# A change to a kernel

A Trainium2 kernel in Tile. Each change is traced through the code before it is run; then its result is given, and at the end why.

## The inputs

From the reference program:

~~~python
D_MODEL = 1024
BATCH = 1
SEQ = 2048
DEPTH = 1
PLE_DIM = 256
GM_HEADS = 8
GM_HEAD_DIM = 64
GM_WIDTH = GM_HEADS * GM_HEAD_DIM
GM_CHUNK = 128
ML_HEADS = 4
ML_HEAD_DIM = 128
ML_WIDTH = ML_HEADS * ML_HEAD_DIM
ML_CHUNK = 128
QK_CONV = 4
FFN_CONV = 3
D_FF = 2816
D_MIX = GM_WIDTH + ML_WIDTH
IN_COLS = 2 * GM_WIDTH + 4 * ML_WIDTH + 2 * ML_HEADS
EPS = 1e-6
kernel_name = "hymba_style_gmlp_mlstm_hybrid"
_first_inputs = setup_inputs
_narrow_inputs = setup_inputs
~~~

The reference program's inputs, by name, type and shape:

~~~text
x: float32 [1, 2048, 1024]
p: float32 [1, 1, 2048, 256]
g_mix: float32 [1, 1024]
w_in: float32 [1, 1024, 3080]
gm_ln_g: float32 [1, 512]
gm_ln_b: float32 [1, 512]
gm_ws: float32 [1, 8, 128, 128]
gm_bs: float32 [1, 8, 128]
ml_conv_w: float32 [1, 4, 1024]
ml_conv_b: float32 [1, 1024]
ml_b_i: float32 [1, 4]
ml_b_f: float32 [1, 4]
ml_norm_g: float32 [1, 512]
w_out: float32 [1, 1024, 1024]
g_ffn: float32 [1, 1024]
w_up: float32 [1, 1024, 5632]
ffn_conv_w: float32 [1, 3, 5632]
ffn_conv_b: float32 [1, 5632]
w_down: float32 [1, 2816, 1024]
g_ple: float32 [1, 1024]
w_ple_gate: float32 [1, 1024, 1024]
w_ple: float32 [1, 256, 1024]
g_final: float32 [1024]
~~~

## The kernel

This version passes the check below. Parts that the changes do not touch are left out, as marked.

~~~python
from contextlib import ExitStack
import numpy as np
import concourse.bass as bass
import concourse.tile as tile
from concourse import mybir
from concourse._compat import with_exitstack
F32 = mybir.dt.float32
F32R = mybir.dt.float32r
AF = mybir.ActivationFunctionType
ALU = mybir.AluOpType
PSUM = bass.MemoryType.PSUM
P = 128
SEQ = 2048
D = 1024
KD = D // P
TB = 512
NB = SEQ // TB
TH = 1024
NH = SEQ // TH
DFF = 2816
NJ = DFF // P
NHEAD = 4
DH = 128
# ... lines 24 to 30 stand in the diff
C_FW, C_FB = 72, 204
C_LNG, C_LNB, C_NG, C_GB = 248, 252, 256, 260
NCOL = 268
@with_exitstack
def trunk_kernel(ctx: ExitStack, tc: tile.TileContext, xT, pT, w_u, w_qk, w_v0, w_v1,
                 w_out, w_up, w_down, w_pg, w_pe, cols, bsB, wsT, out):
    nc = tc.nc
# ... lines 38 to 44 stand in the diff
    hpool = mx.enter_context(tc.tile_pool(name="hpool", bufs=2))
    xpool = mx.enter_context(tc.tile_pool(name="xpool", bufs=2))
    pacc = mx.enter_context(tc.tile_pool(name="pacc", bufs=5, space=PSUM))
    pm = mx.enter_context(tc.tile_pool(name="pm", bufs=3, space=PSUM))
# ... lines 49 to 59 stand in the diff
        lo = hpool.tile([P, KD, TB], F32R, tag="hl", name=nm + "l")
# ... lines 61 to 67 stand in the diff
    def c1(i):
        return col[:, i:i + 1]
    warm = const.tile([P, 1], F32, name="warm")
    V.memset(warm, 0.0)
    A.activation(warm, warm, AF.Copy)
    ones = const.tile([P, P], F32, name="ones")
    G.memset(ones, 1.0)
    ident = const.tile([P, P], F32, name="ident")
    G.affine_select(ident, ones, [[1, P]], ALU.is_equal, 0.0, base=0, channel_multiplier=-1)
    tri = const.tile([P, P], F32, name="tri")
    G.affine_select(tri, ones, [[1, P]], ALU.is_ge, 0.0, base=0, channel_multiplier=-1)
# ... lines 79 to 81 left out
    G.memset(mhalf, -0.5)
    one = const.tile([P, 1], F32, name="one")
    G.memset(one, 1.0)
    def wsplit(src, n, eng=None, leng=None):
        st = wpool.tile([P, 1024], F32, tag="wst", name="wst")
        DMA.dma_start(st[:, :n], src)
        hi = wpool.tile([P, 1024], F32R, tag="whi", name="whi")
        if eng is None:
            A.activation(hi[:, :n], st[:, :n], AF.Copy)
# ... lines 91 to 97 stand in the diff
        if late:
            for i, (wh, wl, mh, ml) in enumerate(pairs):
                PE.matmul(ps, wh, mh, start=(i == 0), stop=False)
                PE.matmul(ps, wh, ml, start=False, stop=False)
            for i, (wh, wl, mh, ml) in enumerate(pairs):
                PE.matmul(ps, wl, mh, start=False, stop=(i == n - 1))
            return
        for i, (wh, wl, mh, ml) in enumerate(pairs):
# ... lines 106 to 108 left out
    def wide(ps, w, h, order=range(KD), late=True):
        mm3(ps, [(w[0][:, k * 128:(k + 1) * 128], w[1][:, k * 128:(k + 1) * 128], h[0][:, k, :], h[1][:, k, :])
                 for k in order], late)
    class SumSq:
        def __init__(self, pool, tag, bufs, eng, n=TB):
            self.pool, self.tag, self.bufs, self.eng, self.n, self.a = pool, tag, bufs, eng, n, None
        def t(self, nm, dt=F32):
            return self.pool.tile([P, self.n], dt, tag=self.tag, name=nm, bufs=self.bufs)
        def add(self, x):
            s = self.t("sq")
            A.activation(s, x, AF.Square)
            if self.a is not None:
                self.eng.tensor_tensor(s, self.a, s, ALU.add)
            self.a = s
        def st1(self):
            self.sh = self.t("sh", F32R)
            V.tensor_copy(self.sh, self.a)
            self.sl = self.t("sl", F32R)
            V.tensor_tensor(self.sl, self.a, self.sh.bitcast(F32), ALU.subtract)
        def st2(self):
            self.st2a(rpool.tile([P, CPB], F32, tag="nr", name="nr")[:, :self.n // 128])
            self.st2b()
        def st2a(self, r):
            mp = pmt()[:, :self.n]
            nt = self.n // 128
            PE.matmul(mp, onesr, self.sh, start=True, stop=False)
            PE.matmul(mp, onesr, self.sl, start=False, stop=True)
            junk = self.t("junk")
            for c in range(nt):
                V.scalar_tensor_tensor(junk[:, c * 128:(c + 1) * 128], mp[:, c * 128:(c + 1) * 128], 1.0, ident, ALU.mult, ALU.mult,
                                       accum_out=r[:, c:c + 1])
            V.tensor_scalar(r, r, 1.0 / D, EPS, ALU.mult, ALU.add)
            G.tensor_tensor(r, r, mhalf[:, :nt], ALU.pow)
            self.r = r
        def st2b(self):
            r, nt = self.r, self.n // 128
            self.dg = [self.t("dg", F32R), self.t("dg", F32R)]
            rh = rpool.tile([P, CPB], F32R, tag="nrh", name="nrh")[:, :nt]
            V.tensor_copy(rh, r)
            rl = rpool.tile([P, CPB], F32R, tag="nrl", name="nrl")[:, :nt]
            V.tensor_tensor(rl, r, rh.bitcast(F32), ALU.subtract)
            idb = ident.rearrange("p (o t) -> p o t", o=1).broadcast_to([P, nt, 128])
            for v, dg in zip((rh, rl), self.dg):
                V.tensor_tensor(dg.rearrange("p (c t) -> p c t", t=128), idb,
                                v.bitcast(F32).rearrange("p (c o) -> p c o", o=1).broadcast_to([P, nt, 128]),
                                ALU.mult)
        def st3(self):
            bp = pmt()[:, :self.n]
            PE.matmul(bp, onesr, self.dg[0], start=True, stop=False)
            PE.matmul(bp, onesr, self.dg[1], start=False, stop=True)
            self.rB = rpool.tile([P, TB], F32, tag="rB", name="rB")[:, :self.n]
            A.activation(self.rB, bp, AF.Copy)
    def ysplit(x, gcol, k, h):
        A.activation(h[0][:, k, :], x, AF.Copy, scale=c1(gcol + k))
        V.scalar_tensor_tensor(h[1][:, k, :], x, c1(gcol + k), h[0][:, k, :].bitcast(F32), ALU.mult, ALU.subtract)
    def stream(src, fn):
        for k in range(0, KD, 2):
            xs = xpool.tile([P, 2, TB], F32, tag="xs", name="xs")
# ... lines 167 to 172 stand in the diff
        sm = mx.enter_context(tc.tile_pool(name="msmall", bufs=2))
        def tt(nm, dt=F32):
            return tp.tile([P, TB], dt, tag="t", name=nm, bufs=NT)
        def mssq():
            return SumSq(tp, "t", NT, V)
        h = hpair("h")
        nq = mssq()
        for k0, k1 in ((0, 1), (1, 2), (2, 4), (4, 6), (6, 8)):
            xs = xpool.tile([P, 2, TB], F32, tag="xs", name="xs")
            DMA.dma_start(xs[:, 0:k1 - k0, :], xT[0, :, k0:k1, :])
            for k in range(k0, k1):
                ysplit(xs[:, k - k0, :], C_GMIX, k, h)
                nq.add(xs[:, k - k0, :])
            if k0 == 0:
                w_first = wsplit(w_v0[0], 2 * GW[0], V, V)
        nq.st1()
        ws = big.tile([P, 8, 128], F32, name="ws")
        bias = big.tile([P, 4, 128], F32, name="bias")
        def gmlp_setup():
            DMA.dma_start(ws, wsT)
            G.affine_select(ws, ws, [[0, 8], [1, 128]], ALU.is_ge, 0.0, base=0, channel_multiplier=-1)
            bs_t = tt("bst")
            DMA.dma_start(bs_t, bsB)
# ... lines 196 to 208 left out
        late = tt("late")[:, 0:P]
# ... lines 210 to 236 left out
        for b in range(NB):
# ... lines 238 to 241 left out
            raw = b == 0
            def rc(t):
                return nq.r[:, t:t + 1] if raw else 1.0
            def tok_group(g, hooks=()):
                n = GW[g]
                hooks = dict(hooks)
# ... lines 248 to 276 left out
            rB = nq.rB
# ... lines 278 to 289 left out
            ex = sm.tile([P, 4, CPB, 4], F32, tag="ex", name="ex")
# ... lines 291 to 308 left out
            def chain3():
                mrh = tp.tile([P, CPB, 129], F32R, tag="mrh", name="mrh", bufs=1)
                mrl = tp.tile([P, CPB, 129], F32R, tag="mrl", name="mrl", bufs=1)
                V.tensor_copy(mrh, mr)
                V.tensor_tensor(mrl, mr, mrh.bitcast(F32), ALU.subtract)
# ... lines 314 to 325 left out
                for hd in range(NHEAD):
# ... lines 327 to 331 left out
                              start=False, stop=True)
                    V.tensor_copy(mend[:, 1, :, hd], mbv[:, :, 127])
                    for c in range(CPB):
                        A.activation(wD[hd][:, c, :], mbv[:, c, :], AF.Exp, scale=-1.0, bias=gc[:, c, hd:hd + 1])
                V.tensor_tensor(ex[:, 1], gc, mend[:, 1], ALU.subtract)
                V.tensor_tensor(ex[:, 2], mend[:, 0], mend[:, 1], ALU.subtract)
                V.tensor_tensor(ex[:, 3], mend[:, 0], mcs, ALU.subtract)
# ... lines 339 to 345 stand in the diff
            ps = tok_group(1, {0: [chain1], 1: [chain2], 2: [chain3]} | ({3: [pend[0].st2]} if b else {}))
            for t in range(CPB):
                evac(gv[:, t, 0:256], ps[t][:, 128:384], t)
                evac(vm1[:, t, 3, 0:128], ps[t][:, 0:128], t)
            ps = tok_group(2, ({2: [nx.st2]} if b + 1 < NB else {}) | ({1: [pend[0].st3]} if b else {}))
            mu = sm.tile([P, CPB, 2], F32, tag="mu", name="mu")
            for t in range(CPB):
# ... lines 353 to 360 left out
            V.tensor_scalar(lrs, mu[:, :, 1], EPS, None, ALU.add)
            G.tensor_tensor(lrs, lrs, mhalf, ALU.pow)
            for t in range(CPB):
                V.tensor_scalar(gv[:, t, :], gv[:, t, :], mu[:, t, 0:1], lrs[:, t:t + 1], ALU.subtract, ALU.mult)
# ... lines 365 to 382 left out
            def qk_tile(j, between=None):
                w = wsplit(w_qk[j], 1024)
                ps = acc()
                got = None
                if between is None:
                    wide(ps, w, h)
                else:
                    got = between(parts(ps, w, h))
                u = tp.tile([P, TB + 3], F32, tag="ub", name="ub")
# ... lines 392 to 507 left out
            def out_first(d):
                w = wsplit(w_out[d], 1024)
                ps = acc()
                def some(ks):
                    for k in ks:
                        c = slice(k * 128, (k + 1) * 128)
# ... lines 514 to 517 left out
            first = [out_first(d) for d in range(2)]
            f0, f1 = first[0][1], first[1][1]
# ... lines 520 to 522 left out
            for _, f in first:
                f((7,))
            if b + 1 < NB:
                hn = hpair("h")
                def split(k, x):
                    f = tt("hf")
                    V.scalar_tensor_tensor(f, x, c1(C_GMIX + k), nx.rB, ALU.mult, ALU.mult)
# ... lines 530 to 536 stand in the diff
                else:
                    w = wsplit(w_out[d], 1024)
                    ps = acc()
                    wide(ps, w, cat, (4, 5, 6, 0, 1, 2, 3, 7))
                xr = tp.tile([P, TB], F32, tag="xr", name="xr")
# ... lines 542 to 879 stand in the diff
                V.tensor_tensor(gs, gs, pp, ALU.mult)
                V.tensor_tensor(x, x, gs, ALU.add)
                f = self.fins[si]
                f.add(x)
                if len(self.segs) > 1:
                    tc.keep_in_program_order(A.activation(x, x, AF.Copy, scale=c1(C_GFIN + d)))
                if d == KD - 1:
# ... lines 887 to 893 stand in the diff
                    for si, (lo, hi) in enumerate(segs):
# ... lines 895 to 904 stand in the diff
                        last.append((d, si, ps))
                        while len(last) > lag and t > 1:
                            self.out_tile(*last.pop(0))
                        if len(segs) > 1 and (d, si) == (KD - 2, 1):
                            self.fins[0].st2()
                for o in last:
                    self.out_tile(*o)
                return self.fins
        def emit_out(o, fin):
            for k in range(KD):
                x = o.x[k]
                V.scalar_tensor_tensor(x, x, c1(C_GFIN + k), fin.rB, ALU.mult, ALU.mult)
                DMA.dma_start(out[o.i, :, k, :], x)
        def emit_half(o, fin, lo, hi, pool):
            for k in (pool + tuple(k for k in range(KD) if k not in pool)):
# ... lines 920 to 938 stand in the diff
                hooks[1] = [fin.st2]
                hooks[3] = [fin.st3, done]
            if b + 1 < NB:
                hooks.setdefault(4, []).append(n3[b + 1].st2b)
                hooks.setdefault(5, []).extend([n3[b + 1].st3, ple[b + 1].start_p, lambda b=b: ple[b + 1].start(range(4))])
                fin, = ple[b].run(hooks)
                ple[b + 1].start(range(4, KD))
                continue
            cut = (0, TB // 2, TB)
            fa, fb = ple[b].run(hooks, cut)
            fa.st3()
            fb.st2()
            emit_half(ple[b], fa, 0, TB // 2, (0, 4))
            fb.st3()
            emit_half(ple[b], fb, TB // 2, TB, (2,))
def _pack(x, p, g_mix, w_in, gm_ln_g, gm_ln_b, gm_ws, gm_bs, ml_conv_w, ml_conv_b, ml_b_i, ml_b_f, ml_norm_g,
          w_out, g_ffn, w_up, ffn_conv_w, ffn_conv_b, w_down, g_ple, w_ple_gate, w_ple, g_final):
    A_ = np.asarray
    def tiles(w):
        k, n = w.shape
        return w.reshape(k // P, P, n // P, P).transpose(2, 1, 0, 3).reshape(n // P, P, (k // P) * P)
    def pc(v):
        return A_(v).reshape(-1, P).T
    x, p, w_in = A_(x)[0], A_(p)[0, 0], A_(w_in)[0]
    xT = x.reshape(NB, TB, KD, P).transpose(0, 3, 2, 1)
    pT = p.reshape(NB, TB, 2, P).transpose(0, 3, 2, 1)
    wu, wv, wqk = w_in[:, 0:512], w_in[:, 512:1024], w_in[:, 1024:2048]
    wvm, wo, wg = w_in[:, 2048:2560], w_in[:, 2560:3072], w_in[:, 3072:3080]
# ... lines 967 to 978 left out
    d = dict(xT=xT, pT=pT, w_u=tiles(wu), w_qk=tiles(wqk), w_v0=v0, w_v1=v1, w_out=tiles(A_(w_out)[0]),
             w_up=tiles(A_(w_up)[0]), w_down=A_(w_down)[0].reshape(NJ, P, D), w_pg=tiles(A_(w_ple_gate)[0]),
             w_pe=A_(w_ple)[0].reshape(2, P, D), cols=cols, bsB=bsB, wsT=wsT)
# ... lines 982 to 995 left out
~~~

## The check

Each version is built for the chip and then run in the instruction-level simulator with its race detector on. The run must end, and the outputs must be finite and agree with the reference within bounds. A version can fail by a data race, a semaphore race, a deadlock, NaN or inf, wrong values, a read of memory that it has not written, or a refusal by the build. The simulator fills memory that was never written with NaN and refuses most reads of bytes that still belong to an earlier tile. Tile gives a tile its slot at its first write; tiles of one tag take their slots in the order in which the code first writes them, while other ready work may be reordered; a deadlock over slots is found when the kernel is built.

## Change 1, to the kernel above

~~~diff
--- before.py
+++ after.py
@@ -24,7 +24,7 @@
 CPB = TB // 128
 EPS = 1e-6
 NQ, NT = 5, 8
-SLOTS = {"k": 28, "r": 4, "w": 6, "x": 7, "l": 9, "m": 13}
+SLOTS = {"k": (28, 1024), "r": (7, 1024), "f": (4, 1024), "w": (2, 3072), "m": (8, 512), "x": (8, 512)}
 GW = [392, 384, 384, 384]
 C_GMIX, C_GFFN, C_GPLE, C_GFIN = 0, 8, 16, 24
 C_QKW, C_QKB = 32, 64
@@ -38,7 +38,7 @@
     V, A, G, PE = nc.vector, nc.scalar, nc.gpsimd, nc.tensor
     DMA = nc.sync
     const = ctx.enter_context(tc.tile_pool(name="const", bufs=1))
-    rpool = ctx.enter_context(tc.tile_pool(name="rpool", bufs=3))
+    rpool = ctx.enter_context(tc.tile_pool(name="rpool", bufs=2))
     dram = ctx.enter_context(tc.tile_pool(name="dram", bufs=1, space=bass.MemoryType.DRAM))
     mx = ExitStack()
     wpool = mx.enter_context(tc.tile_pool(name="wpool", bufs=3))
@@ -49,11 +49,11 @@
     banks = None
     def acc():
         if banks is not None:
-            return banks.tile([P, 512], F32, tag="bank", name="bank")
+            return banks.tile([P, 2, 512], F32, tag="bank", name="bank")[:, 0, :]
         return pacc.tile([P, 512], F32, tag="acc", name="acc")
     def pmt():
         if banks is not None:
-            return banks.tile([P, 512], F32, tag="bank", name="bank")
+            return banks.tile([P, 2, 512], F32, tag="bank", name="bank")[:, 0, :]
         return pm.tile([P, 512], F32, tag="pm", name="pm")
     def hpair(nm):
         hi = hpool.tile([P, KD, TB], F32R, tag="hh", name=nm + "h")
@@ -61,7 +61,7 @@
         return hi, lo
     x1s = [dram.tile([P, KD, TB], F32, name=f"x1s{b}") for b in range(NB)]
     x2s = [dram.tile([P, KD, TB], F32, name=f"x2s{b}") for b in range(NB)]
-    hds = [dram.tile([P, KD, TB], F32, name=f"hds{b}") for b in range(NB)]
+    tds = [{q: dram.tile([P, 4, TB], F32, name=f"td{s}_{q}") for q in range(1, 8)} for s in range(NH)]
     acts = [[dram.tile([P, TH], F32, name=f"act{s}_{j}") for j in range(NJ)] for s in range(NH)]
     col = const.tile([P, NCOL], F32, name="col")
     DMA.dma_start(col, cols)
@@ -91,7 +91,7 @@
         else:
             eng.tensor_copy(hi[:, :n], st[:, :n])
         lo = wpool.tile([P, 1024], F32R, tag="wlo", name="wlo")
-        (leng or G).tensor_tensor(lo[:, :n], st[:, :n], hi[:, :n].bitcast(F32), ALU.subtract)
+        (leng or V).tensor_tensor(lo[:, :n], st[:, :n], hi[:, :n].bitcast(F32), ALU.subtract)
         return hi, lo
     def mm3(ps, pairs, late=True):
         n = len(pairs)
@@ -167,6 +167,27 @@
             DMA.dma_start(xs, src[:, k:k + 2, :])
             for i in range(2):
                 fn(k + i, xs[:, i, :])
+    def ffn_in(b, kk, xs, rB, pair, one):
+        t = tds[b // 2]
+        for i in range(2):
+            V.scalar_tensor_tensor(xs[:, i, :], xs[:, i, :], c1(C_GFFN + kk + 4 * i), rB, ALU.mult, ALU.mult)
+        if b % 2 == 0:
+            for i in range(2):
+                DMA.dma_start(t[1 + i][:, kk, :], xs[:, i, :])
+            return
+        hs = pair()
+        for i in range(2):
+            DMA.dma_start(hs[:, i, :], t[1 + i][:, kk, :])
+        DMA.dma_start(t[3][:, kk, :], xs[:, 1, :])
+        t5, t7, t6, t4 = one(), one(), one(), one()
+        V.tensor_tensor(t7, xs[:, 1, :], xs[:, 0, :], ALU.subtract)
+        DMA.dma_start(t[7][:, kk, :], t7)
+        V.tensor_tensor(t5, xs[:, 0, :], hs[:, 0, :], ALU.subtract)
+        DMA.dma_start(t[5][:, kk, :], t5)
+        V.tensor_tensor(t6, t7, hs[:, 0, :], ALU.add)
+        DMA.dma_start(t[6][:, kk, :], t6)
+        V.tensor_tensor(t4, hs[:, 1, :], t6, ALU.subtract)
+        DMA.dma_start(t[4][:, kk, :], t4)
     with mx:
         big = mx.enter_context(tc.tile_pool(name="mbig", bufs=1))
         tp = mx.enter_context(tc.tile_pool(name="mtmp", bufs=2))
@@ -339,7 +360,7 @@
                 V.scalar_tensor_tensor(ex[:, 0], bc, -1.0, mcs, ALU.mult, ALU.subtract)
                 A.activation(ex, ex, AF.Exp)
                 V.tensor_scalar(ex[:, 1], ex[:, 1], DH ** -0.5, None, ALU.mult)
-            nx = SumSq(tp, "t", NT, G)
+            nx = SumSq(tp, "t", NT, V)
             if b + 1 < NB:
                 stream(xT[b + 1], lambda k, x: nx.add(x))
                 nx.st1()
@@ -530,7 +551,7 @@
                     A.activation(hn[0][:, k, :], f, AF.Copy)
                     V.tensor_tensor(hn[1][:, k, :], f, hn[0][:, k, :].bitcast(F32), ALU.subtract)
                 stream(xT[b + 1], split)
-            nf = SumSq(tp, "t", NT, G)
+            nf = SumSq(tp, "t", NT, V)
             for d in range(KD):
                 if d < 2:
                     ps = first[d][0]
@@ -542,338 +563,245 @@
                 DMA.dma_start(xr, xT[b, :, d, :])
                 V.tensor_tensor(xr, xr, ps, ALU.add)
                 DMA.dma_start(x1s[b][:, d, :], xr)
-                nf.add(xr)
-            nf.st1()
+                if b + 1 < NB:
+                    nf.add(xr)
+            if b + 1 < NB:
+                nf.st1()
             def make_h(b=b, nf=nf):
-                def one_h(k, x):
-                    f = tt("hx")
-                    V.scalar_tensor_tensor(f, x, c1(C_GFFN + k), nf.rB, ALU.mult, ALU.mult)
-                    DMA.dma_start(hds[b][:, k, :], f)
-                stream(x1s[b], one_h)
+                for kk in range(4):
+                    xs = xpool.tile([P, 2, TB], F32, tag="xs", name="xs")
+                    DMA.dma_start(xs, x1s[b][:, kk::4, :])
+                    ffn_in(b, kk, xs, nf.rB, lambda: xpool.tile([P, 2, TB], F32, tag="xs", name="hs"), lambda: tt("hx"))
             pend = (nf, make_h)
             if b + 1 < NB:
                 h, nq = hn, nx
-        nf.st2()
-        nf.st3()
-        make_h()
     with ExitStack() as fx:
         big = fx.enter_context(tc.tile_pool(name="fbig", bufs=1))
         fhalo = big.tile([P, 2 * NJ, 2], F32, name="fhalo")
-        G.memset(fhalo, 0.0)
+        r3 = big.tile([P, NB, CPB], F32, name="r3")
         U = fx.enter_context(tc.tile_pool(name="slots", bufs=1, reuse_waits="tile"))
-        banks = fx.enter_context(tc.tile_pool(name="banks", bufs=8, space=PSUM, reuse_waits="tile"))
+        banks = fx.enter_context(tc.tile_pool(name="banks", bufs=4, space=PSUM, reuse_waits="tile"))
         HALF = 512
-        def S4(tag, nm, dt=F32):
-            return U.tile([P, 1024], dt, tag=tag, name=nm, bufs=SLOTS[tag])
-        def S2(tag, nm, dt=F32):
-            return U.tile([P, 516], dt, tag=tag, name=nm, bufs=SLOTS[tag])
+        ORDER = (1, 2, 6, 5, 7, 3, 4)
+        def slot(tag, nm, dt=F32):
+            n, size = SLOTS[tag]
+            return U.tile([P, size], dt, tag=tag, name=nm, bufs=n)
+        def bank2(nm):
+            return banks.tile([P, 2, 512], F32, tag="bank", name=nm)
         class Slots:
             def __init__(self, tag):
                 self.tag = tag
             def tile(self, shape, dt, tag, name, bufs):
-                return S2(self.tag, name, dt)[:, :shape[1]]
-        ORDER = (1, 2, 6, 5, 7, 3, 4)
-        def load2(src, tag, nm):
-            t = S2(tag, nm)[:, :HALF]
+                return slot(self.tag, name, dt)[:, :shape[1]]
+        def pairs(t):
+            return t.rearrange("p (i t) -> p i t", t=HALF)
+        def load2(src, nm):
+            t = slot("x", nm)
             DMA.dma_start(t, src)
             return t
-        def halves(x, tag, nm, eng):
-            t = S4(tag, nm, F32R)
+        def halves(x, tag, nm):
+            t = slot(tag, nm, F32R)
             A.activation(t[:, :HALF], x, AF.Copy)
-            eng.tensor_tensor(t[:, HALF:], x, t[:, :HALF].bitcast(F32), ALU.subtract)
+            V.tensor_tensor(t[:, HALF:], x, t[:, :HALF].bitcast(F32), ALU.subtract)
             return t
-        def tcombo(prod, get, eng, sub):
-            if prod == 1:
-                x = get(0, 0)
-            elif prod == 2:
-                x = get(1, 0)
-            elif prod == 3:
-                x = get(1, 1)
-            elif prod == 5:
-                x = get(0, 1)
-                eng.tensor_tensor(x, x, get(0, 0), ALU.subtract)
-            elif prod == 7:
-                x = get(1, 1)
-                eng.tensor_tensor(x, x, get(0, 1), ALU.subtract)
-            else:
-                x = get(1, 1)
-                eng.tensor_tensor(x, x, get(0, 1), ALU.subtract)
-                eng.tensor_tensor(x, x, get(0, 0), ALU.add)
-                if prod == 4:
-                    sub.tensor_tensor(x, get(1, 0), x, ALU.subtract)
-            return x
+        def split(x, tag, nm):
+            hi, lo = slot(tag, nm, F32R), slot(tag, nm, F32R)
+            A.activation(hi, x, AF.Copy)
+            V.tensor_tensor(lo, x, hi.bitcast(F32), ALU.subtract)
+            return hi, lo
         class Steps:
             def __init__(self):
-                self.steps = []
-            def add(self, mm, post=None, **early):
-                self.steps.append((mm, post, early))
-            def run(self, ahead):
-                n = len(self.steps)
-                at = {k: 0 for k in ahead}
-                for i, (mm, post, _) in enumerate(self.steps):
-                    for k, far in ahead.items():
-                        while at[k] < min(n, i + far + 1):
-                            f = self.steps[at[k]][2].get(k)
-                            if f:
-                                f()
-                            at[k] += 1
+                self.steps, self.early = [], []
+            def add(self, mm, post=None, early=()):
+                i = len(self.steps)
+                self.steps.append((mm, post))
+                for far, fn in early:
+                    self.early.append((i - far, i, len(self.early), fn))
+            def run(self):
+                early = sorted(self.early, key=lambda e: e[:3])
+                at = 0
+                for i, (mm, post) in enumerate(self.steps):
+                    while at < len(early) and early[at][0] <= i:
+                        early[at][3]()
+                        at += 1
                     mm()
                     if post:
                         post()
         steps = Steps()
-        def up_half(s):
-            blk = (2 * s, 2 * s + 1)
-            T = {}
-            def build_t(prod):
+        T = {}
+        def build_t(s, prod, kk):
+            T[prod, kk] = halves(load2(tds[s][prod][:, kk, :], "hx"), "k", "tt")
+        class Up:
+            def __init__(self, s, j):
+                self.s, self.j, self.op = s, j, {}
+            def load(self):
+                j = self.j
+                self.w = pairs(slot("w", "wr"))
+                DMA.dma_start(self.w[:, 0:2, :], w_up[j].rearrange("p (i t) -> p i t", t=HALF))
+                DMA.dma_start(self.w[:, 2, :], w_up[NJ + j][:, :HALF])
+                DMA.dma_start(self.w[:, 5, :], w_up[NJ + j][:, HALF:])
+            def prep(self, prod):
+                w = self.w
+                if prod == 4:
+                    t = halves(w[:, 5, :], "r", "sw")
+                    self.op[4] = (t[:, :HALF], t[:, HALF:])
+                    return
+                if prod == 1:
+                    x, two = w[:, 0:2, :], (1, 2)
+                elif prod == 6:
+                    V.tensor_tensor(w[:, 4, :], w[:, 2, :], w[:, 5, :], ALU.add)
+                    V.tensor_tensor(w[:, 3, :], w[:, 4, :], w[:, 0, :], ALU.subtract)
+                    x, two = w[:, 3:5, :], (6, 5)
+                else:
+                    x, two = w[:, 0:2, :], (7, 3)
+                    V.tensor_tensor(x, x, w[:, 2:4, :], ALU.subtract)
+                hi, lo = split(x.rearrange("p i t -> p (i t)"), "r", "sw")
+                for i, p in enumerate(two):
+                    self.op[p] = (hi[:, i * HALF:(i + 1) * HALF], lo[:, i * HALF:(i + 1) * HALF])
+            def mm(self, prod):
+                if prod == 1:
+                    self.B = bank2("ub")
+                elif prod == 2:
+                    self.A = bank2("ua")
+                ps = {1: self.B, 6: self.B, 7: self.B, 4: self.B}.get(prod)
+                ps = ps[:, 0, :] if ps is not None else self.A[:, 0 if prod == 2 else 1, :]
+                hi, lo = self.op.pop(prod)
                 for kk in range(4):
-                    x = tcombo(prod, lambda kh, th: load2(hds[blk[th]][:, 4 * kh + kk, :], "x", "hx"), V, V)
-                    T[prod, kk] = halves(x, "k", "tt", V)
-            class J:
-                def __init__(self, j):
-                    self.j, self.s2, self.s, self.fc = j, None, {}, {}
-                def load(self):
-                    self.w = []
-                    for a in range(2):
-                        t = S4("w", "wr")
-                        DMA.dma_start(t, w_up[a * NJ + self.j])
-                        self.w.append(t)
-                def scombo(self, prod):
-                    a11, a12 = self.w[0][:, :HALF], self.w[0][:, HALF:]
-                    a21, a22 = self.w[1][:, :HALF], self.w[1][:, HALF:]
-                    if prod in (1, 2, 4):
-                        x = {1: a11, 2: a12, 4: a22}[prod]
-                    else:
-                        x = S2("m", "sx")[:, :HALF]
-                        if prod == 6:
-                            self.s1 = S2("m", "sx")[:, :HALF]
-                            G.tensor_tensor(self.s1, a21, a22, ALU.add)
-                            G.tensor_tensor(x, self.s1, a11, ALU.subtract)
-                            self.s2 = x
-                        elif prod == 5:
-                            x = self.s1
-                        elif prod == 7:
-                            G.tensor_tensor(x, a11, a21, ALU.subtract)
-                        else:
-                            G.tensor_tensor(x, a12, self.s2, ALU.subtract)
-                    self.s[prod] = halves(x, "r", "sw", G)
-                def mm(self, prod):
+                    t, c = T[prod, kk], slice(kk * 128, (kk + 1) * 128)
+                    first = kk == 0 and prod in (1, 2, 5)
+                    last, on = kk == 3, prod in (6, 7, 3, 4)
+                    PE.matmul(ps, hi[:, c], t[:, :HALF], start=first, stop=False, skip_group_check=on)
+                    PE.matmul(ps, hi[:, c], t[:, HALF:], start=False, stop=False, skip_group_check=on)
+                    PE.matmul(ps, lo[:, c], t[:, :HALF], start=False, stop=last, skip_group_check=on)
+            def snap(self, ps):
+                t = slot("m", "sn")
+                A.activation(t, ps, AF.Copy)
+                return t
+            def conv(self, a, ps):
+                jj = a * NJ + self.j
+                ps = ps.rearrange("p i t -> p (i t)")
+                f = slot("f", "fc")
+                A.activation(f, ps, AF.Identity, scale=c1(C_FW + jj * 3 + 2), bias=c1(C_FB + jj))
+                for i in (1, 2):
+                    w = c1(C_FW + jj * 3 + 2 - i)
+                    V.scalar_tensor_tensor(f[:, i:TH], ps[:, 0:TH - i], w, f[:, i:TH], ALU.mult, ALU.add)
+                    if self.s:
+                        V.scalar_tensor_tensor(f[:, 0:i], fhalo[:, jj, 2 - i:2], w, f[:, 0:i], ALU.mult, ALU.add)
+                if not self.s:
+                    A.activation(fhalo[:, jj, :], ps[:, TH - 2:TH], AF.Copy)
+                if a == 0:
+                    A.activation(f, f, AF.Silu)
+                return f
+            def post(self, prod):
+                ua, ub = self.A if prod != 1 else None, self.B
+                if prod == 1:
+                    self.p1 = self.snap(ub[:, 0, :])
+                elif prod == 2:
+                    V.tensor_tensor(ua[:, 0, :], ua[:, 0, :], self.p1, ALU.add)
+                elif prod == 6:
+                    self.q = self.snap(ub[:, 0, :])
+                elif prod == 5:
+                    self.p5 = self.snap(ua[:, 1, :])
+                elif prod == 7:
+                    V.tensor_tensor(ub[:, 1, :], ub[:, 0, :], self.p5, ALU.add)
+                elif prod == 3:
+                    V.tensor_tensor(ua[:, 1, :], ua[:, 1, :], self.q, ALU.add)
+                    self.fa = self.conv(0, ua)
+                else:
+                    f = self.conv(1, ub)
+                    V.tensor_tensor(f, f, self.fa, ALU.mult)
+                    DMA.dma_start(acts[self.s][self.j], f)
+        def up_half(s, extra):
+            for j in range(NJ):
+                o = Up(s, j)
+                for prod in ORDER:
+                    early = list(extra.get((j, prod), ()))
                     if prod == 1:
-                        self.A = acc()
-                    elif prod in (2, 5):
-                        self.B = acc()
-                    ps = self.A if prod in (1, 6, 7, 4) else self.B
-                    w = self.s.pop(prod)
-                    for kk in range(4):
-                        t, c = T[prod, kk], slice(kk * 128, (kk + 1) * 128)
-                        first = kk == 0 and prod in (1, 2, 5)
-                        last, on = kk == 3, prod in (6, 7, 3, 4)
-                        PE.matmul(ps, w[:, c], t[:, :HALF], start=first, stop=False, skip_group_check=on)
-                        PE.matmul(ps, w[:, c], t[:, HALF:], start=False, stop=False, skip_group_check=on)
-                        PE.matmul(ps, w[:, HALF + kk * 128:HALF + (kk + 1) * 128], t[:, :HALF], start=False, stop=last, skip_group_check=on)
-                def snap(self, ps):
-                    t = S2("m", "sn")[:, :HALF]
-                    A.activation(t, ps, AF.Copy)
-                    return t
-                def conv(self, a, t, ps, plus):
-                    jj = a * NJ + self.j
-                    u = S2("l", "fu")
-                    if plus is None:
-                        A.activation(u[:, 2:HALF + 2], ps, AF.Copy)
-                    else:
-                        V.tensor_tensor(u[:, 2:HALF + 2], ps, plus, ALU.add)
-                    return jj, u
-                def taps(self, a, t, jj, u):
-                    A.activation(u[:, 0:2], fhalo[:, jj, :], AF.Copy)
-                    A.activation(fhalo[:, jj, :], u[:, HALF:HALF + 2], AF.Copy)
-                    f = S2("l", "fc")[:, :HALF]
-                    A.activation(f, u[:, 2:HALF + 2], AF.Identity, scale=c1(C_FW + jj * 3 + 2), bias=c1(C_FB + jj))
-                    for i in (1, 0):
-                        V.scalar_tensor_tensor(f, u[:, i:HALF + i], c1(C_FW + jj * 3 + i), f, ALU.mult, ALU.add)
-                    if a == 0:
-                        A.activation(f, f, AF.Silu)
-                    self.fc[a, t] = f
-                def give(self, t):
-                    x = self.fc[0, t]
-                    V.tensor_tensor(x, x, self.fc[1, t], ALU.mult)
-                    DMA.dma_start(acts[s][self.j][:, t * HALF:(t + 1) * HALF], x)
-                def post(self, prod):
-                    if prod == 1:
-                        self.p1 = self.snap(self.A)
-                    elif prod == 2:
-                        self.taps(0, 0, *self.conv(0, 0, self.B, self.p1))
-                    elif prod == 6:
-                        self.q = self.snap(self.A)
-                    elif prod == 5:
-                        self.p5 = self.snap(self.B)
-                    elif prod == 7:
-                        self.late = self.conv(1, 1, self.A, self.p5)
-                    elif prod == 3:
-                        self.taps(0, 1, *self.conv(0, 1, self.B, self.q))
-                    else:
-                        self.taps(1, 0, *self.conv(1, 0, self.A, None))
-                        self.taps(1, 1, *self.late)
-                        self.give(0)
-                        self.give(1)
-            for p in range(NJ // 2):
-                pair = [J(2 * p + i) for i in range(2)]
-                for prod in ORDER:
-                    for i, o in enumerate(pair):
-                        early = {"sprep": lambda o=o, prod=prod: o.scombo(prod)}
-                        if prod == 1:
-                            early["load"] = o.load
-                        if p == 0 and i == 0:
-                            early["tprep"] = lambda prod=prod: build_t(prod)
-                        steps.add(lambda o=o, prod=prod: o.mm(prod), lambda o=o, prod=prod: o.post(prod), **early)
-        wd = {}
-        n3 = {}
-        r3 = big.tile([P, NB, CPB], F32, name="r3")
-        def down_half(s):
-            blk = (2 * s, 2 * s + 1)
-            got = {}
-            NK = NJ // 2
-            class D:
-                def __init__(self):
-                    self.t, self.sw = {}, {}
-                def load(self, prod, k):
-                    if s == 0 and prod in (1, 2):
-                        j = 2 * k + prod - 1
-                        wd[j] = S4("k", "wd")
-                        DMA.dma_start(wd[j], w_down[j])
-                    need = {1: ((0, 0),), 2: ((1, 0),), 3: ((1, 1),), 5: ((0, 1), (0, 0)), 7: ((1, 1), (0, 1)),
-                            6: ((1, 1), (0, 1), (0, 0)), 4: ((1, 1), (0, 1), (0, 0), (1, 0))}[prod]
-                    for kh, th in need:
-                        got[prod, k, kh, th] = load2(acts[s][2 * k + kh][:, th * HALF:(th + 1) * HALF], "x", "ax")
-                def prep(self, prod, k):
-                    x = tcombo(prod, lambda kh, th: got.pop((prod, k, kh, th)), V, G)
-                    self.t[prod, k] = halves(x, "w", "tt", V)
-                    if prod != 2:
-                        a11, a21 = wd[2 * k][:, :HALF], wd[2 * k][:, HALF:]
-                    if prod != 1:
-                        a12, a22 = wd[2 * k + 1][:, :HALF], wd[2 * k + 1][:, HALF:]
-                    if prod == 1:
-                        x = a11
-                    elif prod in (2, 4):
-                        x = a12 if prod == 2 else a22
-                    else:
-                        x = S2("m", "sx")[:, :HALF]
-                        if prod == 7:
-                            G.tensor_tensor(x, a11, a21, ALU.subtract)
-                        elif prod == 5:
-                            G.tensor_tensor(x, a21, a22, ALU.add)
-                        elif prod == 6:
-                            V.tensor_tensor(x, a21, a22, ALU.add)
-                            G.tensor_tensor(x, x, a11, ALU.subtract)
-                        else:
-                            V.tensor_tensor(x, a12, a21, ALU.subtract)
-                            V.tensor_tensor(x, x, a22, ALU.subtract)
-                            G.tensor_tensor(x, x, a11, ALU.add)
-                    self.sw[prod, k] = halves(x, "r", "sw", G)
-                def mm(self, prod, k):
-                    if k == 0:
-                        if prod == 1:
-                            self.A = [acc() for _ in range(4)]
-                        elif prod in (2, 5):
-                            self.B = [acc() for _ in range(4)]
-                    bank = self.A if prod in (1, 6, 7, 4) else self.B
-                    t, w = self.t.pop((prod, k)), self.sw.pop((prod, k))
-                    for d in range(4):
-                        c = slice(d * 128, (d + 1) * 128)
-                        first = k == 0 and prod in (1, 2, 5)
-                        last, on = k == NK - 1, prod in (6, 7, 3, 4)
-                        PE.matmul(bank[d], w[:, c], t[:, :HALF], start=first, stop=False, skip_group_check=on)
-                        PE.matmul(bank[d], w[:, c], t[:, HALF:], start=False, stop=False, skip_group_check=on)
-                        PE.matmul(bank[d], w[:, HALF + d * 128:HALF + (d + 1) * 128], t[:, :HALF], start=False, stop=last, skip_group_check=on)
-                def snap(self, bank):
-                    out = []
-                    for d in range(4):
-                        t = S2("m", "sn")[:, :HALF]
-                        A.activation(t, bank[d], AF.Copy)
-                        out.append(t)
-                    return out
-                def fetch(self, fh, th):
-                    self.x = [load2(x1s[blk[th]][:, 4 * fh + d, :], "l", "xr") for d in range(4)]
-                def give(self, fh, th, bank, plus):
-                    b = blk[th]
-                    if b not in n3:
-                        n3[b] = SumSq(Slots("l"), None, None, G)
-                    for d in range(4):
-                        x = self.x[d]
-                        V.tensor_tensor(x, x, bank[d], ALU.add)
-                        if plus is not None:
-                            V.tensor_tensor(x, x, plus[d], ALU.add)
-                        DMA.dma_start(x2s[b][:, 4 * fh + d, :], x)
-                        n3[b].add(x)
-                def post(self, prod):
-                    if prod == 1:
-                        self.p1 = self.snap(self.A)
-                    elif prod == 2:
-                        self.give(0, 0, self.B, self.p1)
-                    elif prod == 6:
-                        self.q = self.snap(self.A)
-                    elif prod == 5:
-                        self.p5 = self.snap(self.B)
-                    elif prod == 7:
-                        self.give(1, 1, self.A, self.p5)
-                    elif prod == 3:
-                        self.give(0, 1, self.B, self.q)
-                    else:
-                        self.give(1, 0, self.A, None)
-            def norms():
-                for b in norm_of:
-                    n3[b].st1()
-                    n3[b].st2a(r3[:, b, :])
-            norm_of = (0, 1) if s else ()
-            o = D()
-            for prod in ORDER:
-                for k in range(NK):
-                    post = None
-                    early = {"load": lambda prod=prod, k=k: o.load(prod, k),
-                             "sprep": lambda prod=prod, k=k: o.prep(prod, k)}
-                    if k == NK - 1:
-                        post = lambda prod=prod: o.post(prod)
-                    elif s and prod == 1 and k == 5:
-                        post = norms
-                    if k == NK - 1:
-                        if prod in (2, 7, 3, 4):
-                            early["xload"] = lambda prod=prod: o.fetch(*{2: (0, 0), 7: (1, 1), 3: (0, 1), 4: (1, 0)}[prod])
-                    steps.add(lambda prod=prod, k=k: o.mm(prod, k), post, **early)
-        for s in range(NH):
-            up_half(s)
-        for s in range(NH):
-            down_half(s)
-        steps.run({"load": 6, "xload": 2, "tprep": 8, "sprep": 3})
-        def split4(src, raw, tag, gl=G):
-            st = S4(raw, "wst")
+                        early.append((9, o.load))
+                    if prod in (1, 6, 7, 4):
+                        early.append((4, lambda o=o, prod=prod: o.prep(prod)))
+                    steps.add(lambda o=o, prod=prod: o.mm(prod), lambda o=o, prod=prod: o.post(prod), early)
+        n3 = [SumSq(Slots("m"), None, None, V) for b in range(NB)]
+        class Down:
+            def __init__(self, s, th):
+                self.s, self.th, self.b, self.w, self.op = s, th, 2 * s + th, {}, {}
+            def load(self, j):
+                w = self.w[j] = slot("w", "wd")
+                DMA.dma_start(w[:, 0:1024], w_down[j])
+                DMA.dma_start(w[:, 1024:1536], acts[self.s][j][:, self.th * HALF:(self.th + 1) * HALF])
+            def prep(self, j):
+                w = self.w.pop(j)
+                t = halves(w[:, 1024:1536], "r", "at")
+                self.op[j] = split(w[:, 0:1024], "r", "wd") + (t,)
+            def fetch(self):
+                self.x = []
+                for q in range(4):
+                    x = pairs(slot("f", "xr"))
+                    DMA.dma_start(x, x1s[self.b][:, 2 * q:2 * q + 2, :])
+                    self.x.append(x)
+            def mm(self, j):
+                if j == 0:
+                    self.ps = [bank2("dn") for _ in range(4)]
+                hi, lo, t = self.op.pop(j)
+                for d in range(KD):
+                    ps, c = self.ps[d // 2][:, d % 2, :], slice(d * 128, (d + 1) * 128)
+                    PE.matmul(ps, hi[:, c], t[:, :HALF], start=(j == 0), stop=False)
+                    PE.matmul(ps, hi[:, c], t[:, HALF:], start=False, stop=False)
+                    PE.matmul(ps, lo[:, c], t[:, :HALF], start=False, stop=(j == NJ - 1))
+            def post(self):
+                n = n3[self.b]
+                for q in range(4):
+                    x = self.x[q]
+                    V.tensor_tensor(x, x, self.ps[q], ALU.add)
+                    DMA.dma_start(x2s[self.b][:, 2 * q:2 * q + 2, :], x)
+                    for i in range(2):
+                        n.add(x[:, i, :])
+                n.st1()
+        def down_half(s, extra):
+            for th in range(2):
+                o = Down(s, th)
+                for j in range(NJ):
+                    early = [(3, lambda o=o, j=j: o.load(j)), (2, lambda o=o, j=j: o.prep(j))]
+                    if j == NJ - 1:
+                        early.append((2, o.fetch))
+                    early.extend(extra.get((th, j), ()))
+                    steps.add(lambda o=o, j=j: o.mm(j), o.post if j == NJ - 1 else None, early)
+        wpg, wpe = {}, []
+        def split4(src, tag):
+            st = slot("r", "wst")
             DMA.dma_start(st, src)
-            hi, lo = S4(tag, "whi", F32R), S4(tag, "wlo", F32R)
-            A.activation(hi, st, AF.Copy)
-            gl.tensor_tensor(lo, st, hi.bitcast(F32), ALU.subtract)
-            return hi, lo
-        wpg, wpe = {}, []
-        def pg(d):
-            if d not in wpg:
-                wpg[d] = split4(w_pg[d], "w", "k")
-            return wpg[d]
+            return split(st, tag, "wg")
         class Ple:
             def __init__(self, i):
                 self.i, self.x, self.h = i, [], []
             def start(self, ds=range(KD)):
                 i = self.i
                 for d in ds:
-                    x = load2(x2s[i][:, d, :], "x" if i % 2 == 0 and d < 7 else "l", "xg")
-                    h = S4("k", "hg", F32R)
+                    if i % 2:
+                        x = load2(x2s[i][:, d, :], "xg")
+                    else:
+                        if d % 2 == 0:
+                            self.xp = pairs(slot("f", "xg"))
+                            DMA.dma_start(self.xp, x2s[i][:, d:d + 2, :])
+                        x = self.xp[:, d % 2, :]
+                    h = slot("k", "hg", F32R)
                     A.activation(h[:, :TB], x, AF.Copy, scale=c1(C_GPLE + d))
                     V.scalar_tensor_tensor(h[:, TB:], x, c1(C_GPLE + d), h[:, :TB].bitcast(F32), ALU.mult, ALU.subtract)
                     self.x.append(x)
                     self.h.append(h)
             def start_p(self):
-                self.p = split4(pT[self.i].rearrange("p k t -> p (k t)"), "w", "w")
+                t = slot("w", "pp", F32R)
+                raw = t[:, 2048:3072].bitcast(F32)
+                DMA.dma_start(raw, pT[self.i].rearrange("p k t -> p (k t)"))
+                A.activation(t[:, 0:1024], raw, AF.Copy)
+                V.tensor_tensor(t[:, 1024:2048], raw, t[:, 0:1024].bitcast(F32), ALU.subtract)
+                self.p = t[:, 0:1024], t[:, 1024:2048]
             def out_tile(self, d, si, ps):
                 lo, hi = self.segs[si]
                 pp = acc()[:, :hi - lo]
                 mm3(pp, [(wpe[k][0][:, d * 128:(d + 1) * 128], wpe[k][1][:, d * 128:(d + 1) * 128],
                           self.p[0][:, k * TB + lo:k * TB + hi], self.p[1][:, k * TB + lo:k * TB + hi]) for k in range(2)])
-                gs = S2("m", "gs")[:, :hi - lo]
+                gs = slot("m", "gs")[:, :hi - lo]
                 x = self.x[d][:, lo:hi]
                 V.tensor_tensor(gs, ps, n3[self.i].rB[:, lo:hi], ALU.mult)
                 A.activation(gs, gs, AF.Sigmoid)
@@ -887,7 +815,7 @@
                     f.st1()
             def run(self, hooks, cut=(0, TB)):
                 self.segs = segs = list(zip(cut, cut[1:]))
-                self.fins = [SumSq(Slots("m"), None, None, V if len(segs) > 1 else G, hi - lo) for lo, hi in segs]
+                self.fins = [SumSq(Slots("m"), None, None, V, hi - lo) for lo, hi in segs]
                 last = []
                 lag = 2 - len(segs)
                 for t in range(KD + len(segs) - 1):
@@ -895,10 +823,10 @@
                         d = t - si
                         if not 0 <= d < KD:
                             continue
-                        w = pg(d)
+                        w = wpg[d]
                         ps = acc()[:, :hi - lo]
                         mm3(ps, [(w[0][:, k * 128:(k + 1) * 128], w[1][:, k * 128:(k + 1) * 128],
-                                  self.h[k][:, lo:hi], self.h[k][:, TB + lo:TB + hi]) for k in range(KD)], d > 0)
+                                  self.h[k][:, lo:hi], self.h[k][:, TB + lo:TB + hi]) for k in range(KD)])
                         if si == 0:
                             for fn in hooks.get(d, ()):
                                 fn()
@@ -920,19 +848,54 @@
                 x = o.x[k][:, lo:hi]
                 (G if k in pool else V).tensor_tensor(x, x, fin.rB, ALU.mult)
                 DMA.dma_start(out[o.i, :, k, lo:hi], x)
-        pg(0)
         ple = [Ple(b) for b in range(NB)]
-        ple[0].start()
+        nl = SumSq(Slots("m"), None, None, V)
+        def last_sum(k):
+            nl.add(load2(x1s[NB - 1][:, k, :], "xl"))
+        def last_in(kk):
+            xs = pairs(slot("f", "xl"))
+            DMA.dma_start(xs, x1s[NB - 1][:, kk::4, :])
+            ffn_in(NB - 1, kk, xs, nl.rB, lambda: pairs(slot("f", "hl")), lambda: slot("x", "tl"))
+        ex = {}
+        def at(j, prod, *fns):
+            ex.setdefault((j, prod), []).extend((0, f) for f in fns)
+        for kk in range(4):
+            for prod in ORDER:
+                ex.setdefault((0, prod), []).append((8, lambda prod=prod, kk=kk: build_t(0, prod, kk)))
+        for k in range(KD):
+            at(3 + k // 2, (2, 7)[k % 2], lambda k=k: last_sum(k))
+        at(7, 2, nl.st1)
+        at(7, 5, nl.st2)
+        at(7, 3, nl.st3)
+        for kk in range(4):
+            at(8 + 2 * kk, 5, lambda kk=kk: last_in(kk))
+        up_half(0, ex)
+        ex = {}
+        for i, (prod, kk) in enumerate((p, k) for p in ORDER for k in range(4)):
+            ex.setdefault((i // 18, 4 + i % 18), []).append((0, lambda prod=prod, kk=kk: build_t(1, prod, kk)))
+        down_half(0, ex)
+        ex = {}
+        for b in range(2):
+            at(1 + b, 5, lambda b=b: n3[b].st2a(r3[:, b, :]))
+        up_half(1, ex)
+        ex = {}
+        def pg(d):
+            wpg[d] = split4(w_pg[d], "k")
+        for d in range(KD):
+            ex.setdefault((0, 4 + 2 * d), []).append((0, lambda d=d: pg(d)))
+            ex.setdefault((1, 3 + 2 * d), []).append((0, lambda d=d: ple[0].start((d,))))
+        ex.setdefault((1, 19), []).append((0, ple[0].start_p))
+        down_half(1, ex)
+        steps.run()
         n3[0].st2b()
         n3[0].st3()
-        wpe.extend(split4(w_pe[k], "w", "r") for k in range(2))
-        ple[0].start_p()
+        wpe.extend(split4(w_pe[k], "r") for k in range(2))
         fin = None
         for b in range(NB):
             hooks = {}
             if b == 0:
                 for c in (2, 3):
-                    hooks[c - 1] = [n3[c].st1, lambda c=c: n3[c].st2a(r3[:, c, :])]
+                    hooks[c - 1] = [lambda c=c: n3[c].st2a(r3[:, c, :])]
             if fin is not None:
                 def done(fin=fin, o=ple[b - 1]):
                     emit_out(o, fin)
~~~

### Trace

1. Hunks in order.
- SLOTS: new tags and sizes, with k=28, r=7, f=4 (1024 fp32 each), w=2 (3072), m=8 and x=8 (512).
- rpool: 3 to 2 buffers.
- acc/pmt: after the mixer they take half of a two-bank tile.
- hds becomes tds (DRAM, seven per half). wsplit's low part moves to Vector.
- ffn_in is new. It uses the xs, t, f and x tags.
- nx and nf move to Vector. The last block's nf sum is skipped, and make_h calls ffn_in.
- FFN phase: banks pool 4 x 2 banks; new Up and Down classes; Steps with per-function lead.
- Ple: even blocks load x in pairs from tag f, odd blocks from tag x; start_p uses a w slot.
- Tail: nl, last_sum and last_in, hooks into the halves, order up0, down0, up1, down1.

2. Space. The new slots take 28·4096 + 7·4096 + 4·4096 + 2·12288 + 8·2048 + 8·2048 = 217088 B. The old slots, unpadded, took 38·4096 + 29·2064 = 215504 B. rB goes from 3·2048 to 2·2048. The sums are 221184 against 221648, so the new phase is no larger than the one that fits. PSUM is 4 tiles x 2 banks = 8 banks.

3. Do the tds values match the old tcombo? With xs[:, i] as row half i: t7 = x11−x01, t5 = x01−x00, t6 = t7+x00, t4 = x10−t6, t3 = x11. All agree with `tcombo`. The slice `kk::4` over 8 names kk and kk+4, matching `c1(C_GFFN + kk + 4 * i)`.

4. Who fills tds[1] for block 3? No make_h runs for it after the mixer. last_sum reads x1s[3] at j=3..6, then come nl.st1/st2/st3 at j=7, and `last_in` at j=8, 10, 12, 14 of up0. build_t(1, ...) comes in down0, later. Closed by that order.

5. Up operands. prep(6) makes w4 = a21+a22 and w3 = w4−a11. prep(7) makes a11−a21 and a12−w3. These are the old S values. Up PSUM: B0 gets products 1, 6, 7, 4; A0 gets 2; A1 gets 5, 3; B1 is written by `V.tensor_tensor(ub[:, 1, :], ub[:, 0, :], self.p5, ALU.add)` before product 4 is added to B0. `start=True` for product 5 clears only A's second bank, as the Trainium skill's PSUM page limits the zero region to one 2 KiB bank. Each Vector instruction that reads PSUM has one PSUM input and fp32 output. The values hold.

6. Slots in Up, with i0 the step of product 1. w(j) lives from i0−9 to i0+2, and w(j+2) comes at i0+5, so two suffice. For r, at i0+3 products 6/5 hold 2, 7/3 hold 2, 4 holds 1 and the next j's first holds 2: 7 of 7. At i0+5 it is 2+1+2+2 = 7. Both fit.

7. Slots in Down. Each `prep` takes 3 r tiles with lead 2, so code order asks for 9 before mm(i), against 7. Is that a cycle? mm(i) needs only op(i), already written, and its banks; it may run ahead of the waiting prep and free 3 slots. Not a cycle.

8. Two rB slots in the Ple phase. n3[0].rB, then n3[1].rB at hook 5; fin0.rB at hook 3 of block 1 replaces n3[0]'s. fin0.rB is finished by emit_out in the same hook list, so n3[2].st3 at hook 5 has a slot. Later blocks alternate likewise. In the mixer, lines 278 to 289 and 392 to 507 are left out, so the last uses of rB and the number of t tiles alive around make_h cannot be counted.

9. Tag m in up1: n3[0] and n3[1] hold sh and sl, 4 tiles, plus at most p1/q or q/p5 and a junk, 7 of 8. Tag k in Ple: 16 wpg + 8 h + 4 of the next block = 28 of 28.

10. Tag f, 4 slots. Users are fc in Up (2 alive), last_in (2), `fetch` in Down (`x = pairs(slot("f", "xr"))`, four tiles), and Ple.start for even blocks (`self.xp = pairs(slot("f", "xg"))`, four tiles per block). down1 spans steps 352 to 395, with th=1 at 374 to 395. For th=0, fetch has key 373−2 = 371, and its tiles are released after post at 373.

11. In down1, th=1, the hook `ex.setdefault((1, 3 + 2 * d), []).append((0, lambda d=d: ple[0].start((d,))))` runs at j=3, 5, ..., 17. For d=0, 2, 4, 6 (j=3, 7, 11, 15, steps 377, 381, 385, 389) it takes one f tile each: all 4 slots. Fetch for th=1 has key 395−2 = 393, later than 389. It needs four more f tiles.

12. When do the xg tiles end? `self.x.append(x)` keeps them. out_tile runs `V.tensor_tensor(x, x, gs, ALU.add)`, and emit_out for block 0 reads them at hook 3 of block 1. So no xg tile is released before ple[0].run has produced its outputs.

13. Can ple[0].run go ahead of the waiting fetch? Its matmuls, and before them n3[0].st3, need a `bank` tile. All four belong to Down(1, 1), `self.ps = [bank2("dn") for _ in range(4)]`, until post reads them in `V.tensor_tensor(x, x, self.ps[q], ALU.add)`. That x is the fetched xr tile. Even the first, q=0, needs one f slot.

14. The loop is xr needs an f slot, f needs ple[0]'s output, that output needs a bank, the bank needs post, and post needs xr. Could xr be written before xg by reordering? Tiles of one tag are first written in code order, and xg's come first. Could xg be delayed? For the same reason xr would then wait too. Unlike step 7, the releasing work here depends on the waiting tile.

15. Remaining: ple[0].start_p uses a w slot at th=1 j=19, after Down's last load (j=21, key 392) is traced. Key 393 also holds prep(21), which frees that slot. This adds nothing.

16. Weighing: arithmetic, PSUM groups and space come out sound on the printed lines. The f tag is oversubscribed in a true cycle on every schedule: 4 slots held by xg while 4 xr are required. The forecast is that the build finds a slot deadlock before any simulation.

Verdict before the run: it deadlocks (chance of passing: 4 in 100).

### Result

The version deadlocked.

~~~text
DeadlockException: Deadlock detected!
Tile xr_17586 (needed by I-17587, InstDMACopy from kernel.py::740) is waiting for a slot of tag 'f' of pool 'slots' (bufs=4); all of that tag's slots are held by xg_16999, xg_17143, xg_17287, xg_17431.
Tile hg_18108 (needed by I-18109, InstActivation from kernel.py::788) is waiting for a slot of tag 'k' of pool 'slots' (bufs=28); all of that tag's slots are held by hg_17001, hg_17072, hg_17145, hg_17216, hg_17289, hg_17360, hg_17433, hg_17504, hg_17974, hg_17979, hg_17984, hg_17989, wg_16192, wg_16193, wg_16266, wg_16267, wg_16340, wg_16341, wg_16414, wg_16415, wg_16488, wg_16489, wg_16562, wg_16563, wg_16636, wg_16637, wg_16710, wg_16711.
Tile pp_18388 (needed by I-18389, InstDMACopy from kernel.py::795) is waiting for a slot of tag 'w' of pool 'slots' (bufs=2); all of that tag's slots are held by pp_17575, pp_17968.
If the tiles on a line above must be live at the same time, raise bufs= for their tag or give some of them another tag.
  line 954, in kernel: with tile.TileContext(nc) as tc:
~~~

## Trying a fix

Step 14's cycle, with the counts of steps 10 to 13: xr_17586 waits for tag 'f' (bufs=4), held by four xg tiles of `ple[0]`. The hg_18108 and pp_18388 waits follow from it. Block 0 needs idle slots; tag 'x' has eight throughout `down1`, so the parity swaps.

~~~diff
--- before.py
+++ after.py
@@ -778,5 +778,5 @@
                 i = self.i
                 for d in ds:
-                    if i % 2:
+                    if i % 2 == 0:
                         x = load2(x2s[i][:, d, :], "xg")
                     else:
~~~

Blocks 0 and 2 take eight x slots, blocks 1 and 3 four f slots. `ple[1]` first asks for f after the last `post` is traced, and `emit_out` at hook 3 frees each tag before hook 5 reuses it. Space is unchanged. The risk is in what the deadlock hid: the last block's four bank tiles beside `pp`, the eight m slots, and values. The banks look safe, since `gs` frees `ps` without `pp`. Chance of passing: 80 in 100.

The patched version was refused by the build.

~~~text
DOES NOT COMPILE: [INTERNAL_ERROR] [NCC_INLA001] Unhandled exception with message: === BIR verification failed ===
Reason: Instruction output is consumed by FP32r matmult I-17830 but is not rounded to FP32r
Instruction: I-17584
Opcode: DMACopy
Instruction Source: (DMACopy: I-17584)Source Kernel "kernel:"File "kernel.py",line 795
Output index: 0
Argument AP:
Access Pattern: [[3072,128],[1,1024]]
Offset: 2048
Memory Location: {pp_17583}@SB<0,21376>(128x12288)#Internal DebugInfo: <pp_17583||[128, 3072]>
[cut]
~~~

### A second try, on top of the first

The first fault is gone: the parity patch holds and the build goes on to a refusal that the deadlock had hidden. The message, cut after the location, names I-17584, a DMACopy at line 795 into pp_17583: row 3072, offset 2048, count 1024. That is `raw = t[:, 2048:3072].bitcast(F32)` in `start_p`, filled by `DMA.dma_start(raw, ...)`. The high and low parts in columns 0 to 2047 of the same tile feed the fp32r matmul I-17830. The ranges are disjoint, so the verifier evidently holds this DMA, though it writes other columns of the tile, to fp32r rounding, which it does not give. The change packed the raw copy there; `split4` had kept it apart. The raw data needs its own F32 tile. Tag r has the exact size, 1024. `halves`, `split` and `hg` write F32R tiles only by rounding engine instructions.

~~~diff
--- before.py
+++ after.py
@@ -792,5 +792,5 @@
             def start_p(self):
                 t = slot("w", "pp", F32R)
-                raw = t[:, 2048:3072].bitcast(F32)
+                raw = slot("r", "pr")
                 DMA.dma_start(raw, pT[self.i].rearrange("p k t -> p (k t)"))
                 A.activation(t[:, 0:1024], raw, AF.Copy)
~~~

The DMA now writes an F32 tile that no matmul reads, and `pp` receives only rounded writes. Tag r gains one brief tile: in `down1` it stands between prep 20 and prep 21, and its `pp` slot comes from prep 20, whose r tiles precede it. Later `wpe` holds four of seven, leaving three. Space is unchanged. Values and races have not yet been simulated, which is the main remaining risk. Chance of passing: 79 in 100.

The patched version passed the check.

The run confirms that both edits together pass the check; the patched version was not run on a chip. The parity swap cures the deadlock. It gives up paired loads for blocks 0 and 2, and blocks 1 and 3 gain them. Moving `raw` satisfies the verifier with the same values computed: no matmul read the raw columns, so that edit lifts the refusal and mends no wrong value. Columns 2048 to 3071 of each `pp` tile now stand unused. No run tested that edit without the parity swap.

## Why change 1 failed

The deciding rule is the one stated under "The check": tiles of one tag are first written in code order. A later tile therefore cannot pass an earlier one whose release depends on it. Before the change, `ple[0].start()` stood after `steps.run(...)`, so no Ple tile was requested until every Down fetch had been traced.

The second rule comes from the build's message: what a matmul consumes as FP32r must, where a DMA writes it from a kernel input as here, be written rounded to FP32r. The message points at the raw columns of the tile, which no matmul reads, so the verifier evidently judges the whole tile. The old `split4` gave the raw data an F32 tile of its own.

On a chip. The build stops while the instructions are being ordered, so no program exists and nothing reaches a chip.

On a chip. The first patched version is refused by the build in BIR verification, so no program exists and nothing reaches a chip. The build stops while the instructions are being ordered, so no program exists and nothing reaches a chip.

The trace in hindsight. Steps 11 to 14 decided it, and they hold. The recount agrees: `down1` spans steps 352 to 395, xg is taken at 377, 381, 385 and 389, and fetch has key 393. The 217088 B of step 2 and the 28 of 28 of step 9 also hold.

Step 15 names the wrong release. At key 393 the `start_p` hook comes before prep(21), and the w slot that it takes is the one that prep(20) freed at key 392. Its conclusion stands for the slots, but it passed over the DMA into an F32R tile, the second fault.

Step 8 left the mixer's rB and t tiles open, because lines there are left out. The patched version leaves them as they were, and its pass settles them for the check, as it does step 7's 9 requests against 7 r slots.

To carry over. When a tail phase's loads are hooked early into a loop, list every user of their tag in first-write order up to the loop's last step. Where the tag has too few slots for the early and the later tiles together, check that enough early tiles can be released without anything that the later tiles of that tag must first complete, PSUM slots included. Keep raw DMA data out of a tile whose other columns feed an fp32r matmul.
